# A change to a kernel

A Trainium2 kernel in raw Bass for eight cores. Each change is traced through the code before it is run; then its result is given, and at the end why.

## The inputs

From the reference program:

~~~python
D_MODEL = 1024
BATCH = 8
SEQ = 2048
DEPTH = 1
DEC_BATCH = 128
DEC_SEQ = 4
GM_WIDTH = D_MODEL
GM_HEADS = 8
GM_HEAD_DIM = GM_WIDTH // GM_HEADS
GM_CHUNK = 128
SSM_WIDTH = D_MODEL
SSM_HEAD_DIM = 64
SSM_HEADS = SSM_WIDTH // SSM_HEAD_DIM
SSM_GROUPS = 2
SSM_STATE = 128
SSM_CHUNK = 128
CONV_WIDTH = 4
CONV_DIM = SSM_WIDTH + 2 * SSM_GROUPS * SSM_STATE
MEM_LEN = 256
MEM_HEADS = 4
MEM_WIDTH = D_MODEL
MEM_HEAD_DIM = MEM_WIDTH // MEM_HEADS
MIX_WIDTH = GM_WIDTH + SSM_WIDTH + MEM_WIDTH
SPLIT_SIZES = (2 * GM_WIDTH, GM_WIDTH, SSM_WIDTH, CONV_DIM, SSM_HEADS, MEM_WIDTH, MEM_WIDTH)
IN_WIDTH = sum(SPLIT_SIZES)
SPLIT_POINTS = tuple(int(v) for v in np.cumsum(SPLIT_SIZES)[:-1])
EPS = 1e-6
def setup_inputs(seed: int = 0) -> dict:
    key = jax.random.key(seed)
    ks = jax.random.split(key, 26)
    f32 = jnp.float32
    def nrm(k, shape, scale):
        return jax.random.normal(k, shape, f32) * scale
    u_dt = jax.random.uniform(ks[14], (DEPTH, SSM_HEADS), f32)
    dt0 = jnp.exp(u_dt * (math.log(0.1) - math.log(0.001)) + math.log(0.001))
    return {
        'x_prompt': nrm(ks[0], (BATCH, SEQ, D_MODEL), 1.0),
        'x_sample': nrm(ks[1], (DEC_BATCH, DEC_SEQ, D_MODEL), 1.0),
        'mem_prompt': nrm(ks[2], (BATCH, MEM_LEN, D_MODEL), 1.0),
        'state_ssm': nrm(ks[3], (DEPTH, DEC_BATCH, SSM_HEADS, SSM_HEAD_DIM, SSM_STATE), 0.1),
        'state_conv': nrm(ks[4], (DEPTH, DEC_BATCH, CONV_WIDTH - 1, CONV_DIM), 1.0),
        'cache_mem_k': nrm(ks[5], (DEPTH, DEC_BATCH, MEM_LEN, MEM_HEADS, MEM_HEAD_DIM), 1.0),
        'cache_mem_v': nrm(ks[6], (DEPTH, DEC_BATCH, MEM_LEN, MEM_HEADS, MEM_HEAD_DIM), 1.0),
        'norm_g': 1.0 + nrm(ks[7], (DEPTH, D_MODEL), 0.02),
        'w_in': nrm(ks[8], (DEPTH, D_MODEL, IN_WIDTH), D_MODEL ** -0.5),
        'gm_norm_g': 1.0 + nrm(ks[9], (DEPTH, GM_WIDTH), 0.02),
        'gm_norm_b': nrm(ks[10], (DEPTH, GM_WIDTH), 0.02),
        'gm_w_spatial': nrm(ks[11], (DEPTH, GM_HEADS, GM_CHUNK, GM_CHUNK), 0.05),
        'gm_b_spatial': 1.0 + nrm(ks[12], (DEPTH, GM_HEADS, GM_CHUNK), 0.02),
        'conv_w': nrm(ks[13], (DEPTH, CONV_WIDTH, CONV_DIM), CONV_WIDTH ** -0.5),
        'conv_b': nrm(ks[15], (DEPTH, CONV_DIM), 0.02),
        'dt_bias': dt0 + jnp.log(-jnp.expm1(-dt0)),
        'a_log': jnp.log(jax.random.uniform(ks[16], (DEPTH, SSM_HEADS), f32, minval=1.0, maxval=16.0)),
        'd_skip': 1.0 + nrm(ks[17], (DEPTH, SSM_HEADS), 0.02),
        'ssm_norm_g': 1.0 + nrm(ks[18], (DEPTH, SSM_WIDTH), 0.02),
        'mem_norm_g': 1.0 + nrm(ks[19], (DEPTH, D_MODEL), 0.02),
        'w_mem_k': nrm(ks[20], (DEPTH, D_MODEL, MEM_WIDTH), D_MODEL ** -0.5),
        'w_mem_v': nrm(ks[21], (DEPTH, D_MODEL, MEM_WIDTH), D_MODEL ** -0.5),
        'w_out': nrm(ks[22], (DEPTH, MIX_WIDTH, D_MODEL), MIX_WIDTH ** -0.5),
        'final_norm_g': 1.0 + nrm(ks[23], (D_MODEL,), 0.02),
    }
~~~

## The kernel

This version passes the check below. Parts that the changes do not touch are left out, as marked.

~~~python
import numpy as np
import concourse.bass as bass
import concourse.mybir as mybir
from concourse.bass_utils import run_bass_kernel_spmd
F32 = mybir.dt.float32
BF16 = mybir.dt.bfloat16
AF = mybir.ActivationFunctionType
ALU = mybir.AluOpType
AX = mybir.AxisListType
NCORES = 8
EPS = 1e-6
TT = 2112
# ... lines 13 to 30 left out
    def at(self, stage, *key):
        early = any(isinstance(k, int) and k < 0 for k in key)
        if self.known and not early and (self.eng, stage) + key not in self.table:
            raise KeyError((self.eng, stage) + key)
        return self.sem(stage), self.table.get((self.eng, stage) + key, 0)
# ... lines 36 to 40 left out
    def wait_ge(self, sem, value):
        if value > self.seen.get(sem.name, 0):
            self.seen[sem.name] = value
            self.eng.wait_ge(sem, value)
class Banks:
    def __init__(self, table):
        self.table, self.until, self.turn = table, {}, {}
    def take(self, ring, key, *freed_by, n=1):
        k = self.turn.get(ring, 0)
# ... lines 50 to 52 left out
        self.turn[ring] = k + n
        before = []
# ... lines 55 to 59 left out
    def of(self, *key):
        return self.table.get(("bank",) + key, 0)
def build(table):
# ... lines 63 to 88 left out
    ring = nc.alloc_sbuf_tensor("ring", [128, 5 * 2048], BF16)
    ARENA = 57120
    ar = nc.alloc_sbuf_tensor("ar", [128, ARENA // 2], BF16)
    hnT = hn[:, :].rearrange("p (k t) -> p k t", k=8)
    mixT = mix[:, :].rearrange("p (c t) -> p c t", c=24)
    mixf = mix[:, :].bitcast(F32)
    arf = ar[:, :].bitcast(F32)
    top = [0]
    def view(off, n, dt=F32):
        return arf[:, off // 4:off // 4 + n] if dt == F32 else ar[:, off // 2:off // 2 + n]
    def alloc(n, dt=F32):
        off = top[0]
        top[0] += n * (4 if dt == F32 else 2)
        assert top[0] <= ARENA, top[0]
        return view(off, n, dt)
    ident_f = alloc(128); ones_f = alloc(128); ident_b = alloc(128, BF16); ones_b = alloc(128, BF16); utri_b = alloc(128, BF16)
    sel3 = alloc(32, BF16); seqm_t = alloc(16); hv = alloc(48); cols = alloc(24); dcol = alloc(8)
    eps_c = alloc(1); half_c = alloc(1); st = alloc(128)
    xact_s = alloc(12 * 64, BF16).rearrange("p (c t) -> p c t", c=12)
    mgS = alloc(8 * 64, BF16).rearrange("p (c t) -> p c t", c=8)
    Ts = alloc(64, BF16); toks = alloc(64)
    diagD = alloc(8 * 128, BF16).rearrange("p (c t) -> p c t", c=8)
    common = top[0]
    memnT = alloc(8 * 256, BF16).rearrange("p (k m) -> p k m", k=8)
# ... lines 113 to 118 stand in the diff
    hT = alloc(1024); hTb = [alloc(512, BF16) for i in range(2)]
    ssd0 = top[0]
    Gd = [alloc(1024, BF16) for i in range(2)]; eR = [alloc(1024, BF16) for i in range(2)]
    xsbm = [alloc(640, BF16) for i in range(2)]; xdtE = [alloc(512, BF16) for i in range(2)]
    cbm = alloc(128, BF16)
    bc0 = top[0]
    bcT = alloc(4 * 2048, BF16).rearrange("p (c t) -> p c t", c=4)
    BCI = {8: 0, 9: 2, 10: 1, 11: 3}
    pp = nc.alloc_psum_tensor("pp", [128, 4096], F32)
    ppb = pp[:, :].bitcast(BF16)
    def bank(b, n=1):
        return pp[:, b * 512:(b + n) * 512]
    def bank_bf(b, n=1):
        return ppb[:, b * 1024:(b + n) * 1024]
    C0 = 16 * 1056
    xt = [mixf[:, C0 + i * 1024:C0 + (i + 1) * 1024] for i in range(3)]
    xsb = [mix[:, (C0 + 3072 + i * 512) * 2:(C0 + 3072 + i * 512) * 2 + 1024] for i in range(2)]
    gains = mixf[:, C0 + 4096:C0 + 5120]
    acc = [mixf[:, C0 + 5120 + i * 512:C0 + 5120 + (i + 1) * 512] for i in range(5)]
    sqj = mix[:, (C0 + 7680) * 2:(C0 + 7680) * 2 + 1024]
    raw_e = mixf[:, C0 + 8192:C0 + 8336].rearrange("p (c k) -> p c k", c=12)
    acc_e = mixf[:, C0 + 8336:C0 + 8444].rearrange("p (c k) -> p c k", c=12)
    tmp_e = acc[4][:, 0:108].rearrange("p (c k) -> p c k", c=12)
    stage_cp = mixf[:, C0:C0 + 1536]; stage_cs = mixf[:, C0 + 1536:C0 + 3072]
    tail_s = mixf[:, C0 + 3072:C0 + 3648]
    B0 = 8 * 1056
    cwrow = mixf[:, B0:B0 + 1536]; strow = mixf[:, B0 + 1536:B0 + 3072]; colrow = mixf[:, B0 + 3072:B0 + 3200]
    gains_m = mixf[:, B0 + 3200:B0 + 4224]
    E0 = 12 * 1056
    early = [mix[:, (E0 + i * 1024) * 2:(E0 + i * 1024) * 2 + 2048] for i in range(3)]
    TM = mix[:, (E0 + 3072) * 2:(E0 + 3072) * 2 + 17 * 96].rearrange("p (i c) -> p i c", i=17)
    utri = mixf[:, E0 + 3888:E0 + 4016]; utri_s = mixf[:, E0 + 4016:E0 + 4144]
    same_s = view(ssd0 + 8448, 128)
    dtw = [view(ssd0 + 8960 + i * 1088, 272) for i in range(3)]
    raw_s = view(ssd0, 12 * 112).rearrange("p (c i k) -> p c i k", c=12, i=16)
    acc_s = view(ssd0 + 5376, 768).rearrange("p (c i k) -> p c i k", c=12, i=16)
    tmp_s = xt[2][:, 0:768].rearrange("p (c i k) -> p c i k", c=12, i=16)
    kT_a = mix[:, 20 * TT:20 * TT + 2048].rearrange("p (c m) -> p c m", c=8)
    vm_a = mix[:, 20 * TT + 2048:20 * TT + 4096].rearrange("p (t e) -> p t e", t=2)
    kbf = mix[:, 20 * TT + 4096:20 * TT + 6144].rearrange("p (t e) -> p t e", t=2)
    kv_st = [mixf[:, 20 * 1056 + 3072 + i * 512:20 * 1056 + 3584 + i * 512] for i in range(2)]
    kT = mix[:, 0:2048].rearrange("p (c m) -> p c m", c=8)
    v_tm = mix[:, 2048:4096].rearrange("p (t e) -> p t e", t=2)
# ... lines 162 to 168 stand in the diff
    WT = alloc(1024, BF16).rearrange("p (h t) -> p h t", h=8)
    BD = alloc(512, BF16).rearrange("p (h t) -> p h t", h=8)
    biasj = alloc(1024).rearrange("p (h t) -> p h t", h=8)
    vS = alloc(1024, BF16); w4 = alloc(512); sel4 = alloc(64); same2 = alloc(64)
    late = top[0]
    vg = [alloc(1024) for i in range(5)]
    gg, gb = alloc(1024), alloc(1024)
    k_at = top[0]
    wf, rh2 = alloc(1024), alloc(1024)
    fin = [vg[3][:, 0:512], vg[3][:, 512:1024]]
    top[0] = late
    ua = alloc(2 * TT, BF16).rearrange("p (c t) -> p c t", c=2)
    sg = [alloc(512, BF16) for i in range(3)]
    tmp = [alloc(512) for i in range(2)]
    Kb = [view(k_at + i * 4096, 2048, BF16).rearrange("p (m e) -> p m e", m=2) for i in range(2)]
    kTs = alloc(2048, BF16).rearrange("p (c m) -> p c m", c=8)
    S_all = alloc(512).rearrange("p (m s) -> p m s", m=2)
    top[0] = common
    pTs = alloc(512, BF16).rearrange("p (m s) -> p m s", m=2)
    xr = [alloc(1024) for i in range(3)]
    fgain = alloc(1024)
    Vb = [alloc(2048, BF16).rearrange("p (m e) -> p m e", m=2) for i in range(2)]
    xs_s = alloc(1024, BF16); sxE = alloc(1024, BF16); srh = alloc(256); decP = alloc(128); h0b = alloc(1024, BF16); h0T = alloc(1024, BF16)
# ... lines 192 to 198 left out
    P = Done(nc, "pe", table); D = Done(nc, "dve", table); A = Done(nc, "act", table); G = Done(nc, "pool", table)
    H = Done(nc, "load", table, 16); W = Done(nc, "weight", table, 16); O = Done(nc, "store", table, 16)
    ps = Banks(table)
# ... lines 202 to 231 left out
    def cols_of(q):
        return (q * 512, 512) if q < 4 else (SMP, 64)
    def piece(q):
        return (509 * q, 512) if q < 4 else (2036, TT - 2036)
    def given(q):
        return (0, 512) if q == 0 else (509 * q + 3, 509) if q < 4 else (2039, 9)
    def width(i):
        return 64 if i == 16 else 128
    def third_phase():
        units = [("mk", n, mt) for n in range(2) for mt in range(2)] + [("kT", 0, 0), ("kT", 1, 0)] + [("mv", n, mt) for n in range(2) for mt in range(2)]
        units += [("q", c, q) for c in range(4) for q in range(5)]
        return spread(units, range(16))
    def spread(units, steps):
        parts = [(p, n) for n in steps for p in ("front", "state", "out")]
        seq, done = [], 0
        for k, part in enumerate(parts):
            upto = len(units) * (k + 1) // len(parts)
            seq.append(part)
            seq += units[done:upto]
            done = upto
        return seq
    def fourth_phase():
        def gates(h, cc):
# ... lines 255 to 273 stand in the diff
                        ("attend", 3): queries(h + 2, 1, 4)}
# ... lines 275 to 284 stand in the diff
                upto = len(steps) * (k + 1) // len(work)
                for x in steps[done:upto]:
# ... lines 287 to 293 stand in the diff
                late = [it, ("mg", it[1], 4)]
                continue
            if it[0] not in ("front", "state", "out", "square", "exp"):
                order += late
                late = []
            order.append(it)
            if it[0] in ("state", "front", "square", "exp"):
                order += late
                late = []
        return order
    def last_phase():
        seq = [("softmax", 0), ("first", 0, 5), ("softmax", 1), ("first", 5, 10), ("sfront", 0), ("first", 10, 17), ("sfront", 1), ("first", 17, 24), ("sfront", 2)]
        for m in range(24):
            seq.append(("half", 2 + m // 2, m % 2))
            if m == 0:
                seq.append(("sdiag",))
            seq += [("stB", s) for s in range(16) if 7 * s // 5 + 1 == m]
            seq += [("values", v) for v in range(16) if 7 * v // 5 + 1 == m]
            seq += [("stA", s) for s in range(16) if 7 * s // 5 == m]
            if m == 22:
                seq.append(("ssum",))
        seq.append(("snorm",))
        return seq + [("half", i, half) for i in (14, 16, 15) for half in range(2)]
    SLOT_OUT = {i: k for k, i in enumerate(list(range(15)) + [16, 15])}
    def row_before(i):
        return [j for j in SLOT_OUT if SLOT_OUT[j] == SLOT_OUT[i] - 1][0]
    def sync_program(eng):
        sp = Waiter(eng)
        e = eng
        def rows(t):
            src = x_p[t * 128:(t + 1) * 128, :] if t < 16 else x_s if t == 16 else mem[(t - 17) * 128:(t - 16) * 128, :]
            if t >= 3:
                sp.wait_ge(*D.at("norm", t - 3, "scaled"))
# ... lines 327 to 344 left out
        e.dma_start(out=o_conv_p, in_=stage_cp[0:3, :]).then_inc(*O.mark("conv", 0))
        sp.wait_ge(*D.at("tail", "cs", 2))
        e.dma_start(out=o_conv_s, in_=stage_cs[0:48, :]).then_inc(*O.mark("conv", 1))
        x = 0
        for kind, odst in (("mk", o_mk), ("mv", o_mv)):
            for n in range(2):
                for mt in range(2):
                    sp.wait_ge(*A.at("mem", kind, n, mt))
                    e.dma_start(out=odst[mt * 128:(mt + 1) * 128, n * 512:(n + 1) * 512], in_=kv_st[x % 2]).then_inc(*O.mark("mem%d" % (x % 2), x))
                    x += 1
        sp.wait_ge(*D.at("attn", 3, 3, "m", 1))
# ... lines 356 to 362 left out
        for g in range(2):
            sp.wait_ge(*A.at("ssd", "final", g))
            e.dma_start(out=o_ssm_p[4 * g:4 * g + 4].rearrange("a p n -> p a n"), in_=fin[g].rearrange("p (a n) -> p a n", a=4)).then_inc(*O.mark("ssm"))
# ... lines 366 to 370 left out
        e.dma_start(out=o_gv, in_=vg[16 % 5][0:64, :]).then_inc(*O.mark("gv"))
        def residual_rows(i):
# ... lines 373 to 375 left out
            else:
                before = [j for j in SLOT_OUT if SLOT_OUT[j] == k - 3][0]
                sp.wait_ge(*O.at("y%d" % (k % 3), before))
            e.dma_start(out=xr[k % 3][:width(i), :], in_=x_s if i == 16 else x_p[i * 128:(i + 1) * 128, :]).then_inc(*H.mark("xr%d" % (k % 3), i))
        def finished_rows(i):
            k = SLOT_OUT[i] % 3
            sp.wait_ge(*D.at("out", i, "scaled"))
            e.dma_start(out=y_s if i == 16 else y_p[i * 128:(i + 1) * 128, :], in_=xr[k][:width(i), :]).then_inc(*O.mark("y%d" % k, i))
        def load_state(s, half):
            k = (2 * s + half) % 4
            if s >= 2:
                sp.wait_ge(*O.at("st%d" % k, s - 2, half))
            e.dma_start(out=h0[k].rearrange("p (a n) -> p a n", a=4), in_=st_ssm[s, 4 * half:4 * half + 4].rearrange("a p n -> p a n")).then_inc(*H.mark("h0_%d" % k, s, half))
        def store_state(s, half):
            k = (2 * s + half) % 4
            sp.wait_ge(*D.at("st", s, "new", half))
            e.dma_start(out=o_ssm_s[s, 4 * half:4 * half + 4].rearrange("a p n -> p a n"), in_=h0[k].rearrange("p (a n) -> p a n", a=4)).then_inc(*O.mark("st%d" % k, s, half))
# ... lines 393 to 407 left out
        for it in last_phase():
# ... lines 409 to 425 left out
        for stage in sorted(O.sems):
            sp.wait_ge(O.sems[stage], O.n[stage])
    def pool_program(eng):
        po = Waiter(eng)
        e = eng
        e.dma_start(out=ident_b[:, :], in_=c_ident).then_inc(*W.mark("ident"))
# ... lines 432 to 444 left out
        def root(stage, i, col):
# ... lines 446 to 448 left out
            e.tensor_tensor(st[:L, col + 2:col + 3], st[:L, col + 1:col + 2], half_c[:L, :], ALU.pow).then_inc(*(G.mark("v", i) if stage == "v" else G.mark("out", i) if stage == "out" else G.mark("norm", i, "rstd")))
        load("xbc", 0)
        load("xbc", 1)
        for t in range(19):
            root("norm", t, 4 * (t % 3))
# ... lines 454 to 510 left out
        for it in last_phase():
# ... lines 512 to 526 left out
    def tensor_program(eng):
# ... lines 528 to 549 left out
        def rows_to_columns(t):
            L = width(t)
            pe.wait_ge(*W.at("ident"))
            pe.wait_ge(*D.at("norm", t, "scaled"))
            b = take(SEVEN, ("hnT", t), (A, ("norm", t, "hnT")))
            for k in range(8):
                ins = e.transpose(bank_bf(b)[:, k * L:(k + 1) * L], xsb[t % 2][:L, k * 128:(k + 1) * 128], ident_b[:L, :L])
            ins.then_inc(*P.mark("norm", t))
        def dt_rows(t):
            pe.wait_ge(*W.at("consts"))
            pe.wait_ge(*A.at("norm", t, "hnT"))
# ... lines 561 to 568 left out
        def project(kind, c, q, banks=PROJ):
# ... lines 570 to 573 left out
            for t in range(q * 4, q * 4 + 4) if q < 4 else (16,):
                pe.wait_ge(*A.at("norm", t, "hnT"))
# ... lines 576 to 616 left out
        def split_rows():
            pe.wait_ge(*D.at("dt", "split"))
            for half in range(2):
                b = take(SEVEN, ("T", half), (A, ("dt", "T", half)))
                for i in range(8):
                    ins = e.transpose(bank_bf(b)[0:96, i * 128:(i + 1) * 128], TM[:, half * 8 + i, :], ident_b[:, :])
                ins.then_inc(*P.mark("dt", "T", half))
            b = take(SEVEN, ("T", 2), (A, ("dt", "T", 2)))
            e.transpose(bank_bf(b)[0:96, 0:64], TM[0:64, 16, :], ident_b[0:64, 0:64]).then_inc(*P.mark("dt", "T", 2))
# ... lines 626 to 647 left out
        def front(n):
            g, i = n // 16, n % 16
            t0 = i * 128
            b = take((4,), ("F", n), (A, ("ssd", n, "xsbm")), (D, ("ssd", n, "cbm")))
            pe.wait_ge(*(A.at("conv", "end", "act") if i == 15 else A.at("conv", 11, (i + 1) // 4, "act")))
            for c in range(4):
                e.transpose(bank_bf(b)[:, c * 128:(c + 1) * 128], mixT[:, g * 4 + c, t0:t0 + 128], ident_b[:, :])
            e.transpose(bank_bf(b)[:, 512:640], bcT[:, 2 * g, t0:t0 + 128], ident_b[:, :])
# ... lines 656 to 661 left out
        def lift(n):
# ... lines 663 to 667 left out
            for half in range(2):
                o = R[:, half * 512:(half + 1) * 512]
                e.matmul(o, Tr[0:96, t0:t0 + 128], sel3[0:96, 16 + g * 8 + half * 4:20 + g * 8 + half * 4].unsqueeze(2).to_broadcast([96, 4, 128]), start=False, stop=True, skip_group_check=True)
                ins = e.matmul(o, ident_b[:, :], below[:, :].unsqueeze(1).to_broadcast([128, 4, 128]), start=False, stop=True, skip_group_check=True)
            ins.then_inc(*P.mark("ssd", n, "lift"))
        def state(n):
            pe.wait_ge(*D.at("ssd", n, "xdtE"))
            b = take((7,), ("psn", n), (D, ("ssd", n, "hT")))
            e.matmul(bank(b), xsbm[n % 2][:, 512:640], xdtE[n % 2][:, :], start=True, stop=True).then_inc(*P.mark("ssd", n, "psn"))
# ... lines 677 to 690 left out
                    ins = e.matmul(oh, hTb[n % 2][:, h * 64:(h + 1) * 64], eR[n % 2][:, h * 128:(h + 1) * 128], start=False, stop=True, skip_group_check=True)
            ins.then_inc(*P.mark("ssd", n, "yT"))
        def memory_rows(kind, n, mt):
            b = take(PROJ, (kind, n, mt), (A, ("mem", kind, n, mt)), (D, ("mem", kind, n, mt)))
            for t in (17, 18):
                pe.wait_ge(*A.at("norm", t, "hnT"))
            for half in range(2):
                pe.wait_ge(*loaded(kind, 2 * n + half))
                w = wview(kind, 2 * n + half)
                for k in range(8):
                    ins = e.matmul(bank(b)[:, half * 256:(half + 1) * 256], memnT[:, k, mt * 128:(mt + 1) * 128], w[:, k, :], start=k == 0, stop=k == 7)
            ins.then_inc(*P.mark("mem", kind, n, mt))
        def keys_to_columns(n):
            b = take(PROJ, ("kT", n), (A, ("mem", "kT", n)))
            for mt in range(2):
                pe.wait_ge(*D.at("mem", "mk", n, mt))
            for c in range(4):
                for mt in range(2):
                    ins = e.transpose(bank_bf(b)[:, c * 256 + mt * 128:c * 256 + (mt + 1) * 128], kbf[:, mt, (4 * n + c) * 128:(4 * n + c + 1) * 128], ident_b[:, :])
            ins.then_inc(*P.mark("mem", "kT", n))
        front(0)
        lift(0)
        for it in third_phase():
# ... lines 714 to 721 stand in the diff
                memory_rows(*it)
            elif it[0] == "kT":
                keys_to_columns(it[1])
            else:
                project(*it)
        def scores(h, q):
            b = take(LOW, ("s", h, q), (A, ("attn", h, q, "exp")), n=2)
            for cc in range(2):
                pe.wait_ge(*A.at("proj", "q", 2 * h + cc, q))
            pe.wait_ge(*G.at("mem", "moved"))
            for j in range(4):
                for cc in range(2):
                    ins = e.matmul(bank(b, 2)[:, j * 256:(j + 1) * 256], mixT[:, 16 + 2 * h + cc, q * 512 + j * 128:q * 512 + (j + 1) * 128], kT[:, 2 * h + cc, :],
                                   start=cc == 0, stop=cc == 1)
            ins.then_inc(*P.mark("attn", h, q, "s"))
        def turn(h, q):
            b = take(HIGH, ("pT", h, q), (A, ("attn", h, q, "pT")))
# ... lines 739 to 745 stand in the diff
            for cc in range(2):
                b = take(HIGH, ("o", h, q, cc), (D, ("attn", h, q, "m", cc)))
                for mt in range(2):
                    ins = e.matmul(bank(b), v_tm[:, mt, (2 * h + cc) * 128:(2 * h + cc + 1) * 128], pTb[:, mt * 512:(mt + 1) * 512], start=mt == 0, stop=mt == 1)
                ins.then_inc(*P.mark("attn", h, q, "o", cc))
        def mean_squares(g, q):
            lo, n = cols_of(q)
            b = take(HIGH, ("ms", g, q), (A, ("ynorm", g, q, "ln")))
            pe.wait_ge(*A.at("ynorm", g, q, "sq"))
            for c in range(4):
                ins = e.matmul(bank(b)[:, 0:n], ones_b[:, :], SQ[g][:, c * n:(c + 1) * n], start=c == 0, stop=c == 3)
            ins.then_inc(*P.mark("ynorm", g, q))
        for it in fourth_phase():
            if it[0] == "front":
# ... lines 760 to 768 stand in the diff
                scores(*it[1:])
            elif it[0] == "turn":
                turn(*it[1:])
            elif it[0] == "attend":
                attend(*it[1:])
            elif it[0] in ("square", "gated", "exp"):
                pass
            elif it[0] == "mean":
                mean_squares(*it[1:])
            elif it[0] == "mg" and it[2] < 4:
                project(*it)
            else:
                project(*it, banks=HIGH)
        for g in range(2):
            pe.wait_ge(*D.at("ssd", 15 + 16 * g, "hT"))
            b = take(SEVEN, ("final", g), (A, ("ssd", "final", g)))
            for a in range(4):
                ins = e.transpose(bank(b)[:, a * 128:(a + 1) * 128], hT[:, g * 512 + a * 128:g * 512 + (a + 1) * 128], ident_f[:, :])
            ins.then_inc(*P.mark("ssd", "final", g))
        def gmlp_setup(part):
            if part == 0:
                pe.wait_ge(*H.at("gmlp"))
                for half in range(2):
# ... lines 792 to 835 left out
        def sample_keys(s):
            pe.wait_ge(*W.at("K%d" % (s % 2), s))
            for hb in range(2):
                b = take(SEVEN, ("kTs", s, hb), (A, ("sk", s, "kT", hb)))
                for c in range(4):
                    for mt in range(2):
                        ins = e.transpose(bank_bf(b)[:, c * 256 + mt * 128:c * 256 + (mt + 1) * 128], Kb[s % 2][:, mt, (4 * hb + c) * 128:(4 * hb + c + 1) * 128], ident_b[:, :])
                ins.then_inc(*P.mark("sk", s, "kT", hb))
        def sample_scores(s):
# ... lines 845 to 849 left out
            for mt in range(2):
                for h in range(4):
                    for cc in range(2):
                        ins = e.matmul(bank(b)[:, mt * 16 + h * 4:mt * 16 + h * 4 + 4], kTs[:, 2 * h + cc, mt * 128:(mt + 1) * 128],
# ... lines 854 to 877 left out
        def mixed_ready(i):
# ... lines 879 to 883 left out
            if q < 4:
                for h in range(4):
                    pe.wait_ge(*D.at("attn", h, q, "m", 1))
# ... lines 887 to 909 left out
        def sample_softmax(part):
            if part == 0:
                b = take((4, 5), ("sT",), (A, ("sv", "exp")))
                pe.wait_ge(*D.at("sk", 15, "s"))
                for half in range(2):
                    for mt in range(2):
                        ins = e.transpose(bank(b)[:, half * 256 + mt * 128:half * 256 + (mt + 1) * 128], S_all[:, mt, half * 128:(half + 1) * 128], ident_f[:, :])
                ins.then_inc(*P.mark("sv", "s"))
            else:
                b = take((4, 5), ("spT",), (A, ("sv", "pT")))
                pe.wait_ge(*D.at("sv", "p"))
                for half in range(2):
                    for mt in range(2):
                        ins = e.transpose(bank_bf(b)[:, mt * 256 + half * 128:mt * 256 + (half + 1) * 128], pS[:, half, mt * 128:(mt + 1) * 128], ident_b[:, :])
                ins.then_inc(*P.mark("sv", "pT"))
        def sample_values(s):
            if s == 0:
                take((6,), ("so",), (D, ("sv", "o")))
                pe.wait_ge(*A.at("sv", "pT"))
            pe.wait_ge(*W.at("V%d" % (s % 2), s))
            for c in range(8):
                for mt in range(2):
                    ins = e.matmul(bank(6)[:, c * 64 + 4 * s:c * 64 + 4 * s + 4], Vb[s % 2][:, mt, c * 128:(c + 1) * 128],
                                   pTs[:, mt, s * 16 + (c // 2) * 4:s * 16 + (c // 2) * 4 + 4], start=mt == 0, stop=mt == 1)
            ins.then_inc(*P.mark("sv", "o", s))
        def sample_front():
            b = take((4, 5), ("sF", 0), (A, ("ss", "xs")))
            for c in range(8):
                ins = e.transpose(bank_bf(b)[0:64, c * 128:(c + 1) * 128], xact_s[:, c, :], ident_b[:, :])
# ... lines 939 to 942 left out
            for g in range(2):
                ins = e.transpose(bank_bf(b)[0:64, g * 128:(g + 1) * 128], xact_s[:, 8 + g, :], ident_b[:, :])
# ... lines 945 to 974 left out
        def old_state(s):
            b = take((4, 5), ("h0T", s), (A, ("st", s, "h0T")))
            for a in range(8):
                pe.wait_ge(*A.at("st", s, "h0b", a // 4))
                ins = e.transpose(bank_bf(b)[:, a * 128:(a + 1) * 128], h0b[:, a * 128:(a + 1) * 128], ident_b[:, :])
# ... lines 980 to 995 left out
        for it in last_phase():
# ... lines 997 to 1025 left out
    def vector_program(eng):
# ... lines 1027 to 1063 left out
        def mean(t):
            L = width(t)
            dv.wait_ge(*A.at("norm", t, "ss"))
            e.tensor_scalar(st[:L, 4 * (t % 3) + 1:4 * (t % 3) + 2], st[:L, 4 * (t % 3):4 * (t % 3) + 1], 1.0 / 1024, EPS, ALU.mult, ALU.add).then_inc(*D.mark("norm", t, "ms"))
        def norm(t):
            L = width(t)
            x = xt[t % 3]
            dv.wait_ge(*G.at("norm", t, "rstd"))
            dv.wait_ge(*H.at("x%d" % (t % 3), t))
            dv.wait_ge(*(H.at("gain") if t < 17 else H.at("consts")))
            dv.wait_ge(*P.at("norm", t - 2))
            e.scalar_tensor_tensor(xsb[t % 2][:L, :], x[:L, :], st[:L, 4 * (t % 3) + 2:4 * (t % 3) + 3], (gains if t < 17 else gains_m)[:L, :], ALU.mult, ALU.mult).then_inc(
                *D.mark("norm", t, "scaled"))
# ... lines 1077 to 1081 left out
        mean(0)
        for t in range(4):
            if t < 3:
                mean(t + 1)
            norm(t)
# ... lines 1087 to 1089 left out
        for q in range(4):
            for c in range(12):
# ... lines 1092 to 1100 left out
                if c in (0, 2, 4, 6) and 4 * q + 4 + c // 2 <= 18:
                    mean(4 * q + 4 + c // 2)
                if c in (1, 3, 5, 7) and 4 * q + 4 + c // 2 <= 18:
                    norm(4 * q + 4 + c // 2)
# ... lines 1105 to 1110 left out
        def ends_convolved():
            dv.wait_ge(*A.at("proj", "xbc", "end", 1))
            dv.wait_ge(*D.at("setup", "sc", 1))
            dv.wait_ge(*D.at("norm", 17, "scaled"))
            dv.wait_ge(*P.at("norm", 18))
# ... lines 1116 to 1169 left out
        e.tensor_copy(toks[:, 0:16], tk[0][:, 256:272])
        e.tensor_copy(toks[:, 16:32], tk[1][:, 256:272])
        e.tensor_copy(toks[:, 32:48], tk[2][:, 256:272])
        e.tensor_copy(toks[:, 48:64], dtw[0][:, 256:272]).then_inc(*D.mark("dt", "toks"))
        ends_convolved()
        for j in range(3):
            dv.wait_ge(*P.at("tail", "cp", j))
            dv.wait_ge(*D.at("norm", 18, "scaled"))
# ... lines 1178 to 1183 left out
        def front(n):
# ... lines 1185 to 1189 left out
            e.tensor_copy(cbm[:, :], bank(ps.of("F", n))[:, 384:512]).then_inc(*D.mark("ssd", n, "cbm"))
# ... lines 1191 to 1201 left out
        def state(n):
            g, i = n // 16, n % 16
            hs = hT[:, g * 512:(g + 1) * 512]
            dv.wait_ge(*A.at("ssd", n, "hTb"))
            dv.wait_ge(*A.at("dt", "dec"))
            dv.wait_ge(*D.at("setup", "memset"))
            if i > 0:
                dv.wait_ge(*D.at("ssd", n - 1, "hT"))
            e.tensor_tensor(head3(hs), head3(hs), dec[:, i, g * 8:g * 8 + 8].unsqueeze(2).to_broadcast([128, 8, 64]), ALU.mult).then_inc(*D.mark("step"))
            after()
            dv.wait_ge(*P.at("ssd", n, "psn"))
            e.tensor_tensor(hs, hs, bank(ps.of("psn", n)), ALU.add).then_inc(*D.mark("ssd", n, "hT"))
# ... lines 1214 to 1218 left out
            y = mixT[:, 8 + g * 4:12 + g * 4, i * 128:(i + 1) * 128]
            e.tensor_tensor(y, bank(ps.of("yT", n)).rearrange("p (c l) -> p c l", c=4), y, ALU.mult).then_inc(*D.mark("ssd", n, "gated"))
        front(0)
        products(0)
        for it in third_phase():
            if it[0] == "front":
                front(it[1] + 1)
            elif it[0] == "state":
                state(it[1])
            elif it[0] == "out":
                products(it[1] + 1)
                out(it[1])
            elif it[0] in ("mk", "mv"):
                kind, n, mt = it
                dv.wait_ge(*P.at("mem", kind, n, mt))
                dst = (kbf if kind == "mk" else vm_a)[:, mt, n * 512:(n + 1) * 512]
                e.tensor_copy(dst, bank(ps.of(kind, n, mt))).then_inc(*D.mark("mem", kind, n, mt))
        def attention_max(h, q):
            dv.wait_ge(*P.at("attn", h, q, "s"))
            dv.wait_ge(*A.at("attn", h, q - 2, "exp") if q > 1 else A.at("attn", h - 1, q + 2, "exp"))
            e.tensor_reduce(st[:, 16 + 4 * (q % 2):20 + 4 * (q % 2)], bank(ps.of("s", h, q), 2).rearrange("p (j m) -> p j m", j=4), AX.X, ALU.max, negate=True).then_inc(*D.mark("attn", h, q, "max"))
        def attention_share(h, q):
            sums = st[:, 24 + 4 * (q % 2):28 + 4 * (q % 2)]
# ... lines 1242 to 1248 stand in the diff
                dv.wait_ge(*P.at("attn", h, q, "o", cc))
                dv.wait_ge(*A.at("proj", "mg", 2 * h + cc, q))
                e.tensor_tensor(mixT[:, 16 + 2 * h + cc, q * 512:(q + 1) * 512], bank(ps.of("o", h, q, cc)), mgb[h % 2][:, cc, q * 512:(q + 1) * 512], ALU.mult).then_inc(*D.mark("attn", h, q, "m", cc))
        def group_scale(g, q):
            lo, n = cols_of(q)
            dv.wait_ge(*A.at("ynorm", g, q, "rstd"))
            dv.wait_ge(*D.at("setup", "cols"))
            for c in range(4):
                y = mixT[:, 8 + 4 * g + c, lo:lo + n]
                ins = e.scalar_tensor_tensor(y, y, cols[:, 4 * g + c:4 * g + c + 1], RS[g][:, 0:n], ALU.mult, ALU.mult)
            ins.then_inc(*D.mark("ynorm", g, q, "scaled"))
        for it in fourth_phase():
            if it[0] == "front":
                if it[1] < 31:
                    front(it[1] + 1)
            elif it[0] == "state":
                state(it[1])
            elif it[0] == "out":
                if it[1] < 31:
                    products(it[1] + 1)
                out(it[1])
            elif it[0] == "scores":
                attention_max(*it[1:])
            elif it[0] == "exp":
                attention_share(*it[1:])
            elif it[0] == "attend":
                attention_gate(*it[1:])
            elif it[0] == "mean":
# ... lines 1277 to 1307 left out
        def layer_scale(i):
# ... lines 1309 to 1312 left out
            dv.wait_ge(*P.at("attn", 3, 3, "o", 1))
# ... lines 1314 to 1388 left out
        def sample_softmax(part):
            if part == 0:
                dv.wait_ge(*P.at("sv", "s"))
                dv.wait_ge(*D.at("attn", 3, 3, "p"))
                e.tensor_reduce(st[:, 16:18], bank(ps.of("sT")).rearrange("p (a m) -> p a m", a=2), AX.X, ALU.max, negate=True).then_inc(*D.mark("sv", "max"))
            else:
                dv.wait_ge(*A.at("sv", "exp"))
# ... lines 1396 to 1398 left out
        def sample_front():
# ... lines 1400 to 1405 left out
            e.tensor_copy(bmS[0:64, :], bank_bf(b)[0:64, 0:256]).then_inc(*D.mark("ss", "bm"))
            after()
            for hh in range(2):
                ins = e.tensor_tensor(srh[0:64, hh * 128:(hh + 1) * 128].rearrange("p (i a) -> p i a", i=16), seqm_t[0:64, :].unsqueeze(2).to_broadcast([64, 16, 8]),
                                      toks[0:64, 48:64].rearrange("p (a h) -> p h a", h=2)[:, hh, :].unsqueeze(1).to_broadcast([64, 16, 8]), ALU.mult)
            ins.then_inc(*D.mark("ss", "rh"))
        def sample_rows():
            for g in range(2):
                dv.wait_ge(*P.at("ss", "R", g))
                R = bank(ps.of("sR", g))
                for h in range(8):
                    ins = e.tensor_scalar(R[0:64, h * 64:(h + 1) * 64], R[0:64, h * 64:(h + 1) * 64], toks[0:64, g * 8 + h:g * 8 + h + 1], toks[0:64, 16 + g * 8 + h:16 + g * 8 + h + 1], ALU.subtract, ALU.min)
                ins.then_inc(*D.mark("ss", "R", g))
            dv.wait_ge(*A.at("ss", "xs"))
            e.tensor_tensor(sxE[0:64, :].rearrange("p (h q) -> p h q", h=16), xs_s[0:64, :].rearrange("p (h q) -> p h q", h=16),
                            toks[0:64, 32:48].unsqueeze(2).to_broadcast([64, 16, 64]), ALU.mult).then_inc(*D.mark("ss", "xdtE"))
# ... lines 1422 to 1438 left out
        for it in last_phase():
# ... lines 1440 to 1483 left out
    def scalar_program(eng):
        ac = Waiter(eng)
# ... lines 1486 to 1488 left out
        def squares(t):
            L = width(t)
            ac.wait_ge(*H.at("x%d" % (t % 3), t))
            ac.wait_ge(*D.at("norm", t - 3, "scaled"))
            ac.wait_ge(*A.at("norm", t - 1, "ss"))
            e.activation(sqj[:L, :], xt[t % 3][:L, :], AF.Square, accum_out=st[:L, 4 * (t % 3):4 * (t % 3) + 1]).then_inc(*A.mark("norm", t, "ss"))
        def to_columns(t):
            L = width(t)
            ac.wait_ge(*P.at("norm", t))
            dst = hnT[:, :, t * 128:t * 128 + L] if t < 17 else memnT[:, :, (t - 17) * 128:(t - 16) * 128]
            e.copy(dst, bank_bf(ps.of("hnT", t))[:, 0:8 * L].rearrange("p (k l) -> p k l", k=8)).then_inc(*A.mark("norm", t, "hnT"))
# ... lines 1500 to 1524 left out
        def evacuate(kind, c, q):
# ... lines 1526 to 1528 left out
            if kind == "z":
                if c < 4:
                    ac.wait_ge(*D.at("setup", "sc", 1))
                    ac.wait_ge(*D.at("setup", "cols"))
                    if c == 3:
                        ac.wait_ge(*D.at("norm", 18, "scaled"))
# ... lines 1535 to 1538 left out
            elif kind == "q":
                if c < 4:
                    ac.wait_ge(*O.at("conv", 1))
                    ac.wait_ge(*A.at("conv", 11, 3, "act"))
                else:
                    ac.wait_ge(*G.at("mem", "moved"))
                    for x in range(2):
                        ac.wait_ge(*O.at("mem%d" % x, 6 + x))
                e.mul(mixT[:, 16 + c, lo:lo + n], src, 0.0625).then_inc(*A.mark("proj", kind, c, q))
            elif kind == "mg":
# ... lines 1549 to 1551 left out
                else:
# ... lines 1553 to 1555 left out
                    ac.wait_ge(*D.at("attn", h - 2, 3, "m", 1))
# ... lines 1557 to 1559 left out
            elif kind == "u":
                ac.wait_ge(*D.at("v", 16, "gv"))
                ac.wait_ge(*O.at("gv"))
# ... lines 1563 to 1587 left out
        e.activation(hv[:, 16:32], hv[:, 16:32], AF.Exp).then_inc(*A.mark("setup", "a"))
# ... lines 1589 to 1592 left out
        for c in range(2, 8):
            for q in range(5):
                evacuate("z", c, q)
                if (c, q) == (2, 0):
                    ac.wait_ge(*D.at("dt", "abs"))
                    e.activation(tmpA, tmpA, AF.Exp, scale=-1.0).then_inc(*A.mark("step"))
# ... lines 1599 to 1602 left out
                if (c, q) == (2, 3):
                    ac.wait_ge(*P.at("dt", "aend"))
                    ac.wait_ge(*D.at("dt", "wl"))
                    e.activation(tk[3], bank(ps.of("aend"))[:, 0:272], AF.Exp).then_inc(*A.mark("dt", "dec"))
                    ac.wait_ge(*D.at("dt", "wl"))
                    e.activation(tk[2], tk[2], AF.Exp).then_inc(*A.mark("dt", "w"))
                if (c, q) == (3, 2):
                    for half in range(2):
                        ac.wait_ge(*P.at("dt", "T", half))
                        e.copy(Tr[0:96, half * 1024:(half + 1) * 1024], bank_bf(ps.of("T", half))[0:96, :]).then_inc(*A.mark("dt", "T", half))
                    ac.wait_ge(*P.at("dt", "T", 2))
                    e.copy(Ts[0:96, :], bank_bf(ps.of("T", 2))[0:96, 0:64]).then_inc(*A.mark("dt", "T", 2))
# ... lines 1615 to 1619 left out
        def front(n):
# ... lines 1621 to 1624 left out
            ac.wait_ge(*D.at("dt", "toks"))
            e.copy(xsbm[n % 2][:, :], bank_bf(ps.of("F", n))[:, 0:640]).then_inc(*A.mark("ssd", n, "xsbm"))
            ac.wait_ge(*P.at("ssd", n, "R"))
            e.activation(eR[n % 2][:, :], bank(ps.of("R", n), 2), AF.Exp).then_inc(*A.mark("ssd", n, "eR"))
        def exponents(n):
            ac.wait_ge(*P.at("ssd", n, "lift"))
            e.activation(Gd[n % 2][:, :], bank(ps.of("R", n), 2), AF.Exp).then_inc(*A.mark("ssd", n, "G"))
        def state(n):
            g, i = n // 16, n % 16
            ac.wait_ge(*(D.at("ssd", n - 1, "hT") if i > 0 else D.at("setup", "memset")))
            ac.wait_ge(*P.at("ssd", n - 2, "yT"))
            e.copy(hTb[n % 2][:, :], hT[:, g * 512:(g + 1) * 512]).then_inc(*A.mark("ssd", n, "hTb"))
        stages = [0]
        def memory_rows(kind, n, mt):
            x = stages[0]
            stages[0] += 1
            ac.wait_ge(*P.at("mem", kind, n, mt))
            ac.wait_ge(*D.at("mem", kind, n, mt))
            ac.wait_ge(*A.at("conv", 11, 3, "act"))
            if x >= 2:
                ac.wait_ge(*O.at("mem%d" % (x % 2), x - 2))
            e.copy(kv_st[x % 2], bank(ps.of(kind, n, mt))).then_inc(*A.mark("mem", kind, n, mt))
        def keys_to_columns(n):
            ac.wait_ge(*P.at("mem", "kT", n))
            e.copy(kT_a[:, 4 * n:4 * n + 4, :], bank_bf(ps.of("kT", n)).rearrange("p (c m) -> p c m", c=4)).then_inc(*A.mark("mem", "kT", n))
        front(0)
        state(0)
        exponents(0)
        for it in third_phase():
            if it[0] == "front":
                front(it[1] + 1)
            elif it[0] == "state":
                exponents(it[1] + 1)
                state(it[1] + 1)
            elif it[0] in ("mk", "mv"):
                memory_rows(*it)
            elif it[0] == "kT":
                keys_to_columns(it[1])
            elif it[0] in ("z", "q"):
# ... lines 1664 to 1674 stand in the diff
            ac.wait_ge(*P.at("attn", h, q, "pT"))
            ac.wait_ge(*(P.at("attn", h, q - 1, "o", 1) if q > 0 else P.at("attn", h - 1, 3, "o", 1)))
            e.copy(pTb, bank_bf(ps.of("pT", h, q))).then_inc(*A.mark("attn", h, q, "pT"))
        def squared(g, q):
            for i in range(4):
                ac.wait_ge(*D.at("ssd", 16 * g + 4 * q + i, "gated"))
            if g == 0:
                ac.wait_ge(*D.at("ssd", 15, "cTe"))
            else:
                ac.wait_ge(*D.at("attn", 2, 3, "m", 1))
            ac.wait_ge(*P.at("ynorm", g, q - 1))
            e.activation(SQ[g].rearrange("p (c t) -> p c t", c=4), mixT[:, 8 + 4 * g:12 + 4 * g, q * 512:(q + 1) * 512], AF.Square).then_inc(*A.mark("ynorm", g, q, "sq"))
        def factors(g, q):
            ac.wait_ge(*P.at("ynorm", g, q))
            ac.wait_ge(*D.at("ynorm", g, q - 1, "scaled"))
            e.activation(RS[g], bank(ps.of("ms", g, q)), AF.Ln, bias=eps_c[:, :], scale=1.0 / 512).then_inc(*A.mark("ynorm", g, q, "ln"))
            after()
            e.activation(RS[g], RS[g], AF.Exp, scale=-0.5).then_inc(*A.mark("ynorm", g, q, "rstd"))
        for it in fourth_phase():
            if it[0] == "front":
                if it[1] < 31:
                    front(it[1] + 1)
            elif it[0] == "state":
                if it[1] < 31:
                    exponents(it[1] + 1)
                    state(it[1] + 1)
            elif it[0] == "exp":
                exp_scores(*it[1:])
            elif it[0] == "turn":
                turned(*it[1:])
            elif it[0] == "square":
                squared(*it[1:])
            elif it[0] == "mean":
# ... lines 1708 to 1718 left out
        for i in range(17):
            L = width(i)
            for half in range(2):
# ... lines 1722 to 1725 left out
                if i == 3:
                    ac.wait_ge(*O.at("ssm"))
# ... lines 1728 to 1730 left out
        def sample_keys(s):
            for hb in range(2):
# ... lines 1733 to 1735 left out
                e.copy(kTs[:, 4 * hb:4 * hb + 4, :], bank_bf(ps.of("kTs", s, hb)).rearrange("p (c m) -> p c m", c=4)).then_inc(*A.mark("sk", s, "kT", hb))
# ... lines 1737 to 1755 left out
        def sample_softmax(part):
            if part == 0:
                ac.wait_ge(*D.at("sv", "max"))
                ac.wait_ge(*D.at("gmlp", 7, 4, "out"))
                for a in range(2):
                    ins = e.activation(pS[:, a, :], bank(ps.of("sT"))[:, a * 256:(a + 1) * 256], AF.Exp, bias=st[:, 16 + a:17 + a], accum_out=st[:, 24 + a:25 + a])
                ins.then_inc(*A.mark("sv", "exp"))
            else:
                ac.wait_ge(*P.at("sv", "pT"))
                ac.wait_ge(*P.at("gmlp", 7, 3))
                e.copy(pTs[:].rearrange("p m s -> p (m s)"), bank_bf(ps.of("spT"))[:, 0:512]).then_inc(*A.mark("sv", "pT"))
        def sample_front():
            ac.wait_ge(*P.at("ss", "xs"))
            e.copy(xs_s[0:64, :], bank_bf(ps.of("sF", 0))[0:64, :]).then_inc(*A.mark("ss", "xs"))
        def sample_rows():
            for g in range(2):
                ac.wait_ge(*D.at("ss", "R", g))
                e.activation(sG[0:64, g * 512:(g + 1) * 512], bank(ps.of("sR", g))[0:64, :], AF.Exp).then_inc(*A.mark("ss", "G", g))
        def sample_decays():
            ac.wait_ge(*P.at("ss", "E"))
            ac.wait_ge(*P.at("out", 0, 1))
            e.activation(seR, bank(ps.of("sE")).rearrange("p (c t) -> p c t", c=8), AF.Exp).then_inc(*A.mark("ss", "eR"))
            ac.wait_ge(*P.at("ss", "decP"))
            e.activation(decP[:, :], bank(ps.of("decP"))[:, 0:128], AF.Exp).then_inc(*A.mark("ss", "decP"))
# ... lines 1780 to 1786 left out
        def old_state(s):
            ac.wait_ge(*P.at("st", s, "h0T"))
            ac.wait_ge(*P.at("st", s - 1, "po"))
            e.copy(h0T[:, :], bank_bf(ps.of("h0T", s))).then_inc(*A.mark("st", s, "h0T"))
            if s < 15:
                narrow(s + 1)
        for it in last_phase():
# ... lines 1794 to 1813 left out
            elif it[0] == "snorm":
                for g in range(2):
# ... lines 1816 to 1818 left out
                    e.activation(srs[g], srs[g], AF.Exp, scale=-0.5).then_inc(*A.mark("ynorm", g, 4, "rstd"))
# ... lines 1820 to 1889 left out
~~~

## The check

Each version is built for the chip and then run in the instruction-level simulator with its race detector on. The run must end, and the outputs must be finite and agree with the reference within bounds. A version can fail by a data race, a semaphore race, a deadlock, NaN or inf, wrong values, a read of memory that it has not written, or a refusal by the build. The simulator fills memory that was never written with NaN and refuses most reads of bytes that still belong to an earlier tile.

## Change 1, to the kernel above

~~~diff
--- before.py
+++ after.py
@@ -113,6 +113,7 @@
     wdt = alloc(128, BF16).rearrange("p (k c) -> p k c", k=8)
     cwc = alloc(12 * 8).rearrange("p (c k) -> p c k", c=12)
     Tr = alloc(2048, BF16)
+    tk_at = top[0]
     tk = [alloc(272) for i in range(4)]
     below = alloc(128, BF16)
     s1, lnd, wgt, dec = [t.rearrange("p (i h) -> p i h", i=17) for t in tk]
@@ -162,7 +163,7 @@
     mgb = [mix[:, 4096:8192].rearrange("p (c t) -> p c t", c=2),
            view(bc0, 4096, BF16).rearrange("p (c t) -> p c t", c=2)]
     memnT_f = memnT.rearrange("p k m -> p (k m)")
-    pb, pTb = memnT_f[:, 0:1024], memnT_f[:, 1024:2048]
+    pbs, pTb = [memnT_f[:, 0:1024], view(tk_at, 1024, BF16)], memnT_f[:, 1024:2048]
     SQ = [view(bc0, 2048, BF16), mix[:, 4096:6144]]
     RS = [view(bc0 + 4096, 512), mixf[:, 3072:3584]]
     top[0] = common
@@ -255,19 +256,21 @@
             return [("mg", 2 * h + cc, q) for q in range(4)] + [("gated", 2 * h + cc)]
         def queries(h, cc, *qs):
             return [("q", 2 * h + cc, q) for q in qs]
-        def norms(g, q):
-            return [("square", g, q), ("mean", g, q)]
+        def norm(g, q):
+            return [("mean", g, q)] + ([("square", g, q + 1)] if q < 3 else [])
         def F(n):
             return [("front", n)]
         def S(n):
             return [("state", n)]
         def O(n):
             return [("out", n)]
-        seq = F(16) + gates(0, 0) + S(16) + norms(0, 0) + O(16) + F(17) + norms(0, 1) + gates(0, 1) + S(17) + norms(0, 2) + O(17) + norms(0, 3)
+        seq = F(16) + [("square", 0, 0)] + gates(0, 0) + S(16) + norm(0, 0) + O(16) + F(17) + norm(0, 1) + gates(0, 1) + S(17) + norm(0, 2) + O(17)
         free = [18, 21, 24, 28, 32]
         for h in range(4):
             steps = [x for n in range(free[h], free[h + 1]) for x in (F(n), S(n), O(n))]
             fill = {}
+            if h == 0:
+                seq += norm(0, 3)
             if h < 2:
                 fill = {("scores", 0): queries(h + 2, 0, 0), ("exp", 0): queries(h + 2, 0, 1), ("scores", 1): queries(h + 2, 0, 2), ("exp", 1): gates(h + 1, 0), ("turn", 1): queries(h + 2, 0, 3),
                         ("scores", 2): queries(h + 2, 0, 4), ("exp", 2): queries(h + 2, 1, 0, 1), ("scores", 3): queries(h + 2, 1, 2), ("exp", 3): gates(h + 1, 1), ("turn", 3): queries(h + 2, 1, 3),
@@ -275,10 +278,10 @@
             elif h == 2:
                 fill = {("exp", 1): gates(3, 0), ("exp", 3): gates(3, 1)}
             else:
-                fill = {("scores", 0): norms(1, 0), ("exp", 1): norms(1, 1), ("exp", 2): norms(1, 2)}
-            work = [[("scores", h, 0)], [("exp", h, 0)]]
+                fill = {("scores", 0): [("square", 1, 0)], ("exp", 1): norm(1, 0), ("exp", 2): norm(1, 1), ("attend", 2): norm(1, 2)}
+            work = [[("scores", h, 0)], [("exp", h, 0)], [("scores", h, 1)]]
             for q in range(4):
-                work += [[("turn", h, q)], [("scores", h, q + 1)], [("attend", h, q)], [("exp", h, q + 1)]] if q < 3 else [[("turn", h, q)], [("attend", h, q)]]
+                work += [[("turn", h, q)]] + ([[("exp", h, q + 1)]] if q < 3 else []) + [[("attend", h, q)]] + ([[("scores", h, q + 2)]] if q < 2 else [])
             done = 0
             for k, piece in enumerate(work):
                 seq += piece
@@ -287,7 +290,7 @@
                     seq += x
                 done = upto
                 seq += fill.get((piece[0][0], piece[0][2]), [])
-        seq, late = seq + [("square", 1, 3)], []
+        late = []
         order = []
         for it in seq:
             if it[0] == "gated":
@@ -714,8 +717,8 @@
             if it[0] == "front":
                 front(it[1] + 1)
             elif it[0] == "state":
+                state(it[1])
                 lift(it[1] + 1)
-                state(it[1])
             elif it[0] == "out":
                 out(it[1])
             elif it[0] in ("mk", "mv"):
@@ -739,7 +742,7 @@
             pe.wait_ge(*D.at("attn", h, q, "p"))
             for j in range(4):
                 for mt in range(2):
-                    ins = e.transpose(bank_bf(b)[:, mt * 512 + j * 128:mt * 512 + (j + 1) * 128], pb[:, j * 256 + mt * 128:j * 256 + (mt + 1) * 128], ident_b[:, :])
+                    ins = e.transpose(bank_bf(b)[:, mt * 512 + j * 128:mt * 512 + (j + 1) * 128], pbs[q % 2][:, j * 256 + mt * 128:j * 256 + (mt + 1) * 128], ident_b[:, :])
             ins.then_inc(*P.mark("attn", h, q, "pT"))
         def attend(h, q):
             pe.wait_ge(*A.at("attn", h, q, "pT"))
@@ -760,9 +763,9 @@
                 if it[1] < 31:
                     front(it[1] + 1)
             elif it[0] == "state":
+                state(it[1])
                 if it[1] < 31:
                     lift(it[1] + 1)
-                state(it[1])
             elif it[0] == "out":
                 out(it[1])
             elif it[0] == "scores":
@@ -1242,7 +1245,7 @@
             dv.wait_ge(*A.at("attn", h, q, "exp"))
             e.reciprocal(sums, sums).then_inc(*D.mark("step"))
             after()
-            p3 = pb.rearrange("p (j m) -> p j m", j=4)
+            p3 = pbs[q % 2].rearrange("p (j m) -> p j m", j=4)
             e.tensor_tensor(p3, p3, sums.unsqueeze(2).to_broadcast([128, 4, 256]), ALU.mult).then_inc(*D.mark("attn", h, q, "p"))
         def attention_gate(h, q):
             for cc in range(2):
@@ -1664,11 +1667,12 @@
                 evacuate(*it)
         def exp_scores(h, q):
             ac.wait_ge(*D.at("attn", h, q, "max"))
-            ac.wait_ge(*P.at("attn", h, q - 1, "pT") if q > 0 else P.at("attn", h - 1, 3, "pT"))
+            ac.wait_ge(*P.at("attn", h, q - 2, "pT") if q > 1 else P.at("attn", h - 1, q + 2, "pT"))
+            ac.wait_ge(*D.at("dt", "toks"))
             ac.wait_ge(*D.at("attn", h, q - 2, "p") if q > 1 else D.at("attn", h - 1, q + 2, "p"))
             ac.wait_ge(*P.at("mem", "mv", 1, 1))
             for j in range(4):
-                ins = e.activation(pb[:, j * 256:(j + 1) * 256], bank(ps.of("s", h, q), 2)[:, j * 256:(j + 1) * 256], AF.Exp,
+                ins = e.activation(pbs[q % 2][:, j * 256:(j + 1) * 256], bank(ps.of("s", h, q), 2)[:, j * 256:(j + 1) * 256], AF.Exp,
                                    bias=st[:, 16 + 4 * (q % 2) + j:17 + 4 * (q % 2) + j], accum_out=st[:, 24 + 4 * (q % 2) + j:25 + 4 * (q % 2) + j])
             ins.then_inc(*A.mark("attn", h, q, "exp"))
         def turned(h, q):
~~~

### Trace

1. The hunks in diff order.
 - `tk_at = top[0]` names the offset of the four 272-float `tk` tiles.
 - `pb` becomes `pbs`: slot 0 in `memnT_f`, slot 1 a new view at `tk_at`.
 - `norms` becomes `norm(g, q)`, which emits `mean(q)` then `square(q + 1)`. The opening `seq` gets `square(0,0)` early and `norm(0,3)` at h == 0.
 - The fills for h == 3 change, and `work` is reordered so that scores run further ahead.
 - The trailing `("square", 1, 3)` is removed.
 - TensorE runs `state(n)` before `lift(n+1)`, in both phases.
 - `turn`, `attention_share` and `exp_scores` index `pbs[q % 2]`. `exp_scores` waits on pT of q-2 and on `dt toks`.

2. Where does slot 1 lie? It is 1024 bf16, 2048 bytes. `tk[0]` and `tk[1]` cover 0 to 2176 from `tk_at`, so `wgt` (from 2176) and `dec` (from 3264) are untouched. `dec` is read in `state` to the end, so this matters. `s1` and `lnd` are last read, in the printed lines, by the `toks` copies. Those are on VectorE, whose queue is strict FIFO by the Trainium skill's PSUM page, and the new wait on `D.at("dt", "toks")` covers them. Readers in left-out lines cannot be checked.

3. Is slot 1 overwritten too early by the next layout? From `common`, `tk_at` is 4096 + 2048 + 384 + 4096 = 10624, so the slot is 10624 to 12672. The later layout puts `w4` at 9216 to 11264, `sel4` and `same2` up to 11776, and `vg[0]` from there. The sync queue waits on `D.at("attn", 3, 3, "m", 1)` before lines 356 to 362, which are left out. That mark follows `o(3,3)`, which follows the last turn. For loads behind that wait, the overlap closes.

4. Slot reuse: `exp(q)` writes `pbs[q % 2]`; the previous reader is turn q-2. For q = 0 the wait is `P.at("attn", h - 1, 2, "pT")`, for q = 1 pT of (h-1, 3), for q = 2 pT of (h, 0). Each matches its slot. The retained `D ... "p"` waits protect the sums in `st`, which alternate likewise. At h = 0 the key has -1, and `at` returns 0. No race here.

5. `state(n)` before `lift(n+1)`: state needs `xdtE(n)` and the bank 7 release by `gated(n-1)`, both issued in earlier trips on VectorE. ScalarE's `exponents(n+1)` waits on lift, then `state(n+1)` copies after `hT(n)`, which needs psn(n). TensorE issues psn(n) and then lift without needing that copy. Nothing circular in the printed lines; lines 663 to 667 of lift are left out.

6. Pipelined order inside one h: s0, exp0, s1, turn0, exp1, attend0, s2, turn1, exp2, attend1, s3, turn2, exp3, attend2, turn3, attend3.
 - TensorE: s0, s1, turn0, attend0, s2, turn1, attend1, s3, turn2, attend2, turn3, attend3.
 - ScalarE: exp0, turned0, exp1, turned1, exp2, turned2, exp3, turned3.
 - VectorE: max0, share0, max1, share1, gate0, max2, share2, gate1, max3, share3, gate2, gate3.
 If LOW held only one pair of banks, s1 would wait for exp0, which needs only max0. share1 before gate0 needs exp1, which needs max1 and follows turned0; turned0 needs p0 from share0. turn1 may need gate0's bank; gate0 comes after share1, which does not need turn1. By itself this interleaving closes.

7. Opening sequence: F16, square(0,0), mg, S16, mean(0,0), square(0,1), and so on, then mean(0,3) before scores(0,0). Every square of group 0 waits on gated 0 to 15, all issued by the end of the third phase. `SQ[0]` reuse is held by `P.at("ynorm", g, q - 1)`, whose mean is now earlier in the order. This closes, and mean(0,3) still precedes the h = 1 gates that reuse `bc0`.

8. Group 1 in h = 3: can its squares find their inputs? `free[3]` to `free[4]` is 28 to 32, so `steps` has 12 entries: F28, S28, O28, ..., F31, S31, O31. `work` has 3 + 4 + 4 + 3 + 2 = 16 pieces, numbered 0 to 15:
 s0, e0, s1, t0, e1, a0, s2, t1, e2, a1, s3, t2, e3, a2, t3, a3.
 `upto = len(steps) * (k + 1) // len(work)` gives, at k = 0, 0; at k = 4, 3; at k = 8, 6; at k = 13, 168 // 16 = 10; at k = 14, 11; at k = 15, 12.
 - square(1,0) after s0 needs gated 16 to 19: issued in h = 0.
 - `("exp", 1): norm(1, 0)` gives square(1,1), needing gated 20 to 23: issued by the end of h = 1.
 - `("exp", 2): norm(1, 1)` gives square(1,2), needing gated 24 to 27: issued in h = 2.
 - `("attend", 2): norm(1, 2)` gives mean(1,2) and square(1,3) at k = 13.
 square(1,3) waits on `D.at("ssd", 16 * g + 4 * q + i, "gated")` for 28 to 31. At k = 13 only ten steps are out, the last F31; O31 is emitted at k = 15, after its piece.

9. Does the late O31 only delay ScalarE, or close a loop? The tail of `seq` is: a2, F31, mean(1,2), square(1,3), t3, S31, a3, O31. No `gated` item is in h = 3, so the reordering loop leaves this order alone. Per engine:
 - ScalarE: `squared(1, 3)`, then `turned(3, 3)`. The first blocks on gated 31.
 - TensorE: turn(3,3), state(31), attend(3,3), out(31). `attend` waits on `A.at("attn", h, q, "pT")`, incremented by `turned(3, 3)`.
 - VectorE: group_scale(1,2), state(31), attention_gate(3,3), out(31). The gate waits on `P.at("attn", h, q, "o", cc)`; gated 31 is marked in the later `out(31)`.
 So ScalarE waits for VectorE's out(31), which stands behind gate(3,3), which needs TensorE's o(3,3), which needs ScalarE's pT(3,3), queued behind the square. TensorE's own out(31), which makes yT(31), is also behind attend(3,3).

10. Could a release come from elsewhere? gated 31 is marked only in VectorE's `out`, and the `ssd` count for it comes last in that program. Each of these three engines' programs is issued here in the order of `fourth_phase()`, and a blocked wait holds what follows. The removed `seq + [("square", 1, 3)]` had put this square after O31, where the loop did not exist.

11. Forecast: the slot change, the swap and the pipelining close in the printed lines. The square of the last quarter of group 1 is issued before the chunk that feeds it, with pT(3,3) behind it. That is a cycle over three engines on every schedule, so the version stops in a deadlock before outputs can be compared.

Verdict before the run: it deadlocks (chance of passing: 3 in 100).

### Result

The version deadlocked.

~~~text
DeadlockException: Deadlock detected!
simulate(): machine quiescent with 5 timeline(s) still parked — deadlock:
  Core 0: DVE waits for PE, PE waits for ACT, ACT waits for DVE.
  Core 0: DVE is stuck at I-8825 (EventSemaphore, just before kernel.py:1254): pe_attn (Sem135) is 62 and must be >= 63. PE I-4028 (Matmult, kernel.py:752) would add 1, but comes 3 instructions after I-4025, where PE is stuck; 1 more instruction would add to it.
  Core 0: PE is stuck at I-4025 (EventSemaphore, just before kernel.py:752): act_attn (Sem136) is 31 and must be >= 32. ACT I-10686 (TensorCopy, kernel.py:1681) would add 1, but comes 3 instructions after I-10683, where ACT is stuck.
  Core 0: ACT is stuck at I-10683 (EventSemaphore, just before kernel.py:1690): dve_ssd (Sem128) is 191 and must be >= 192. DVE I-8831 (TensorTensor, kernel.py:1223) would add 1, but comes 6 instructions after I-8825, where DVE is stuck.
  Core 0: PL is stuck at I-11319 (EventSemaphore, just before kernel.py:452): dve_v (Sem148) is 0 and must be >= 1. DVE I-8839 (TensorScalarPtr, kernel.py:1310) would add 1, but comes 14 instructions after I-8825, where DVE is stuck; 34 more instructions would add to it.
  Core 0: SP is stuck at I-11618 (EventSemaphore, just after kernel.py:356): dve_attn (Sem137) is 62 and must be >= 64. DVE I-8826 (TensorTensor, kernel.py:1254) would add 1, but comes 1 instruction after I-8825, where DVE is stuck; 1 more instruction would add to it.
~~~

## Trying a fix

Steps 8 and 9 found this: ACT at 1690 waits in `squared(1, 3)` for dve_ssd 192, DVE at 1254 for pe_attn 63, PE at 752 for act_attn 32. `("attend", 2): norm(1, 2)` sets it off; only that square has to move, and behind `("out", 31)` is enough.

~~~diff
--- before.py
+++ after.py
@@ -279,5 +279,5 @@
                 fill = {("exp", 1): gates(3, 0), ("exp", 3): gates(3, 1)}
             else:
-                fill = {("scores", 0): [("square", 1, 0)], ("exp", 1): norm(1, 0), ("exp", 2): norm(1, 1), ("attend", 2): norm(1, 2)}
+                fill = {("scores", 0): [("square", 1, 0)], ("exp", 1): norm(1, 0), ("exp", 2): norm(1, 1), ("attend", 2): [("mean", 1, 2)], ("attend", 3): [("square", 1, 3)]}
             work = [[("scores", h, 0)], [("exp", h, 0)], [("scores", h, 1)]]
             for q in range(4):
~~~

The fill of `("attend", 3)` is added after that piece's steps, so the square follows O31, as in the passing kernel. ScalarE then reaches `turned(3, 3)` after `factors(1, 2)`, freeing o(3,3), the gate and `out(31)`. Every wait before the stop was already met. What remains is the handover of `pbs` slot 1 to `w4` and `vg[0]`, whose writers are partly left out; the late waits on attention marks make a clash unlikely. Chance of passing: 85 in 100.

The patched version passed the check.

The run confirms that moving `("square", 1, 3)` behind O31 ends the deadlock; the patched version was not run on a chip. The patch cures the fault and gives up only that square's early place; appending the square to `seq` would serve as well. "The handover of `pbs` slot 1 to `w4` and `vg[0]`" is false: the slot overlaps `vS` and `w4`. Calling a clash unlikely was a guess at left-out writers.

## Why change 1 failed

One `fourth_phase()` list orders the fourth phase of the TensorE, VectorE and ScalarE programs, and a blocked wait holds what follows it on its engine; this rule comes from the code. The kernel before the change appended the last square after O31, which kept it clear of the attention items. A chip would hang too, since these are real semaphore waits; the debugging page of the Trainium skill lists unsatisfiable waits as a cause of hangs.

The trace in hindsight. The forecast of the trace was right. Steps 8 and 9 decided it.

Step 3 is false. "4096 + 2048 + 384 + 4096 = 10624" miscounts `wdt`: `alloc(128, BF16)` is 256 bytes, so `tk_at` is 8832 past `common`, and the slot runs from 8832 to 10880, over `vS` and `w4`, not `vg[0]`.

Step 8 is false in "gated 16 to 19: issued in h = 0": 16 and 17 come in the opening `seq`. Step 7 is false, without effect on the forecast, in "Every square of group 0 waits on gated 0 to 15": `squared(0, q)` waits for gated 4q to 4q + 3, and for `cTe` of 15.

Steps 2, 3 and 5 rested partly on left-out lines. The patched version keeps the second slot, the state-before-lift order and the pipelining, and it passed, so no simulator fault arose there.

To carry over. When work is moved into an issue list that several in-order engines share, find for each moved wait where its increment now stands in that list. If it stands later, check whether the items between, or the item that makes the increment, need something queued behind the blocked wait.
